# A change to a kernel

A Trainium2 kernel in raw Bass. Each change is traced through the code before it is run; then its result is given, and at the end why.

## The inputs

From the reference program:

~~~python
D_MODEL = 1024
BATCH = 1
SEQ = 512
DEPTH = 2
GRID_W = 64
CTX_LEN = 256
N_MIXERS = 3
N_MOD = 9
EPS = 1e-6
ROPE_BASE = 10000.0
D_FF = 128 * ((8 * D_MODEL + 3 * 128 - 1) // (3 * 128))
MLA_HEADS = D_MODEL // 128
MLA_NOPE = 128
MLA_ROPE = 64
MLA_V = 128
MLA_Q_RANK = 3 * D_MODEL // 8
MLA_KV_RANK = D_MODEL // 4
Q_BLOCK = 128
RET_HEADS = D_MODEL // 256
RET_DK = 256
RET_DV = 512
RET_CHUNK = 128
S5_GROUP = 16
S5_GROUPS = D_MODEL // S5_GROUP
S5_STATE = 64
S5_CHUNK = 128
DT_MIN = 1e-3
DT_MAX = 1e-1
N_MLA = (DEPTH + N_MIXERS - 1) // N_MIXERS
N_RET = (DEPTH + N_MIXERS - 2) // N_MIXERS
N_S5 = (DEPTH + N_MIXERS - 3) // N_MIXERS
kernel_name = 'hybrid_mla_retention_s5_dit'
~~~

The reference program's inputs, by name, type and shape:

~~~text
x: float32 [1, 512, 1024]
c: float32 [1, 1024]
ctx: float32 [1, 256, 1024]
c_ctx: float32 [1024]
ada_w: float32 [2, 1024, 9216]
ada_b: float32 [2, 9216]
norm_g: float32 [2, 3, 1024]
ffn_w_in: float32 [2, 2, 1024, 5632]
ffn_w_out: float32 [2, 2, 2816, 1024]
mla_w_in: float32 [1, 1024, 704]
mla_q_norm: float32 [1, 384]
mla_kv_norm: float32 [1, 256]
mla_w_uq: float32 [1, 384, 1536]
mla_w_ukv: float32 [1, 256, 2048]
mla_q_gain: float32 [1, 192]
mla_k_gain: float32 [1, 192]
mla_w_o: float32 [1, 1024, 1024]
ret_w_in: float32 [1, 1024, 6144]
ret_log1m_gamma: float32 [1, 2, 4]
ret_gn_gain: float32 [1, 2048]
ret_w_o: float32 [1, 2048, 1024]
s5_lam_re: float32 [0, 2, 64, 64]
s5_lam_im: float32 [0, 2, 64, 64]
s5_log_dt: float32 [0, 2, 64]
s5_b_re: float32 [0, 2, 64, 64, 16]
s5_b_im: float32 [0, 2, 64, 64, 16]
s5_c_re: float32 [0, 2, 64, 16, 64]
s5_c_im: float32 [0, 2, 64, 16, 64]
s5_d: float32 [0, 1024]
s5_glu_w: float32 [0, 1024, 2048]
s5_glu_b: float32 [0, 2048]
~~~

## The kernel

This version passes the check below. Parts that the changes do not touch are left out, as marked.

~~~python
from contextlib import ExitStack, contextmanager
import numpy as np
import concourse.bass as bass
from concourse import mybir
F32 = mybir.dt.float32
F32R = mybir.dt.float32r
ACT = mybir.ActivationFunctionType
ALU = mybir.AluOpType
AX_X = mybir.AxisListType.X
P = 128
D = 1024
KD = D // P
S, L = 512, 256
T = S + L
# ... lines 15 to 17 left out
N_MOD = 9
EPS = 1e-6
HEADS, NOPE, ROPE, DV = 8, 128, 64, 128
Q_RANK, KV_RANK = 384, 256
PAIRS = HEADS // 2
# ... lines 23 to 35 left out
HALVES = ((0, L), (L, L))
# ... lines 37 to 39 left out
TILES = [(0, q) for q in (4, 0, 1, 2, 3)] + [(1, q) for q in (0, 1, 2, 3, 4)]
C_BANKS = (2, 5, 6, 7, 1, 4, 0, 3)
C_ORDER = (4, 6, 0, 7, 5, 1, 2, 3)
E_BANKS = ((1, 0), (0, 0), (4, 0), (3, 0), (2, 0), (5, 0), (2, L), (5, L))
Q_HI = 3 * 384
FIRST_CTX = ((2, 0, 5, L), (6, 0, 7, L))
# ... lines 46 to 48 left out
_at = 0
for _name, _n in (("c", KD * 2), ("ada_b", 2 * N_MOD * KD), ("norm_g", 6 * KD * 2), ("q_norm", 3), ("kv_norm", 2),
                  ("qg_nope", 1), ("qg_rope", 1), ("kg_nope", 1), ("kg_rope", 1), ("gn", 16), ("log1m", 8)):
# ... lines 52 to 58 stand in the diff
        self.n, self.i, self.per = {}, None, {}
    def ahead(self, sem, n):
        k = self.n.get(sem.name, 0) + n
# ... lines 62 to 64 left out
    def next(self, sem, n=1):
        v = self.ahead(sem, n)
        self.n[sem.name] = self.n.get(sem.name, 0) + n
        return v
    @contextmanager
    def loop(self, eng, times, per):
        before = dict(self.n)
        self.per = {s.name: v for s, v in per.items()}
        with eng.Fori(0, times) as i:
            self.i = i
            yield i
        took = {k: v - before.get(k, 0) for k, v in self.n.items() if v != before.get(k, 0)}
        assert took == self.per, f"an iteration takes {took}"
        for k, v in took.items():
            self.n[k] = before.get(k, 0) + v * times
        self.i, self.per = None, {}
def build(nc, weights, ada0, ada, c_rows, vecs, consts, x_in, rope_mla, rope_ret, dist_in, out):
    with ExitStack() as ctx:
        def sb(name, shape, dt=F32, where=ctx):
            return where.enter_context(nc.sbuf_tensor(name, shape, dt))
        def sem(name):
            return ctx.enter_context(nc.semaphore(name))
        ps = ctx.enter_context(nc.psum_tensor("ps", [P, 8, 512], F32))
# ... lines 88 to 92 left out
        xn_plain = sb("xn_plain", [P, 2, KD * T])
        raw = sb("raw", [P, 2, UNIT])
        wh = sb("wh", [P, 2, UNIT], F32R)
        wl_mem = ExitStack()
        wl = sb("wl", [P, 2, UNIT], F32R, wl_mem)
        wl_mem.close()
# ... lines 99 to 107 stand in the diff
        coef = sb("coef", [P, 2, KD, 2])
        lg = sb("lg", [P, 7, 8])
        row = sb("row", [P, 3, 2, 2])
        eps = sb("eps", [P, 1])
        table = sb("table", [P, 1])
        def v(name):
            a, b = _cols[name]
            return vec[:, a:b]
# ... lines 116 to 139 left out
        pre_sq = sb("pre_sq", [P, 4, T], F32, pre_mem)
        pre_kv = sb("pre_kv", [P, 4, T], F32, pre_mem)
        pre_mem.close()
        qn = sb("qn", [P, 2, 2, T], F32R, mla_mem)
        kn = sb("kn", [P, 2, 2, T], F32R, mla_mem)
        cs = sb("cs", [P, 2, S], F32, mla_mem)
        sqb = sb("sqb", [P, T], F32, mla_mem)
        nrm = sb("nrm", [P, 3, T], F32, mla_mem)
# ... lines 148 to 159 left out
        far = sb("far", [P, DIST_W - L], F32, ret_mem)
        ret_mem.close()
        dec_flat = dec[:].rearrange("p a t -> p (a t)")
        dec_lat, dec_ctx = dec_flat[:, 0:DIST_W], dec_flat[:, DIST_W:DIST_W + 640]
        xf = [t[:].rearrange("p k t -> p (k t)") for t in (xnh, xnl)]
# ... lines 165 to 173 stand in the diff
        loaded, x_loaded = sem("loaded"), sem("x_loaded")
        raw_full = [sem(f"raw_full{s}") for s in range(2)]
        w_hi = [sem(f"w_hi{s}") for s in range(2)]
        w_ready = [sem(f"w_ready{s}") for s in range(2)]
# ... lines 178 to 186 left out
        dve_step = sem("dve_step")
# ... lines 188 to 192 left out
        y_full, y_added = sem("y_full"), sem("y_added")
        lat_full = sem("lat_full")
        item_full, item_sq, item_ms, item_std = sem("item_full"), sem("item_sq"), sem("item_ms"), sem("item_std")
# ... lines 196 to 201 stand in the diff
        wo_used, heads_full = sem("wo_used"), sem("heads_full")
        q_part, early_hi = sem("q_part"), sem("early_hi")
        o_full, o_hi, o_ready = sem("o_full"), sem("o_hi"), sem("o_ready")
# ... lines 205 to 212 left out
        def two_tiles(bank):
            return ps[:, bank, :].rearrange("p (t e) -> p t e", t=2)
# ... lines 215 to 219 left out
        def _(sp):
            c = Count()
            sp.dma_start(vec[:], vecs).then_inc(loaded, 16)
            sp.dma_start(mats[:], consts[:, 0:N_MATS]).then_inc(loaded, 16)
# ... lines 224 to 230 left out
            with c.loop(sp, (N_UNITS - 2) // 2, {w_ready[0]: 1, w_ready[1]: 1}) as i:
                for s in range(2):
                    sp.wait_ge(w_ready[s], c.next(w_ready[s]))
                    sp.dma_start(raw[:, s, :], weights[bass.ds(i * 2 + (2 + s), 1)].rearrange("u p e -> (u p) e")
                                 ).then_inc(raw_full[s], 16)
            if N_UNITS % 2:
                sp.wait_ge(w_ready[0], c.next(w_ready[0]))
# ... lines 238 to 244 left out
        def _(pool):
# ... lines 246 to 265 left out
            pool.wait_ge(item_full, 5)
            pool.dma_start(wl_plain[:, 1, UNIT - 4 * P:UNIT], consts[:, N_MATS:N_MATS + 4 * P]).then_inc(heads_full, 16)
# ... lines 268 to 274 left out
        def _(pe):
            c = Count()
            mm = nc.tensor.matmul
# ... lines 278 to 281 left out
            def w(s, a, n=P):
                return wh[:, s, a:a + n], wl[:, s, a:a + n]
            def xn(k, a, n):
                return xnh[:, k, a:a + n], xnl[:, k, a:a + n]
            def quarter_sums(bank, at, sq, n_tok, first=True, last=True, mat=ones):
                n = n_tok // 4
                for g in range(4):
                    ins = mm(ps[32 * g:32 * g + 32, bank, at:at + n], mat, sq[:, g * n:g * n + n],
                             start=first, stop=last)
                return ins
            def spread(banks, inv, n_tok, heads=False):
                n = n_tok // 4
                for g in range(4):
                    mat = quarter[:, 2 * g:2 * g + 1].to_broadcast([P, P]) if not heads else by_head[:, g, :]
# ... lines 296 to 329 left out
            def ffn(n_streams, slot, parts=STREAMS, start=False, in_quarters=False):
# ... lines 331 to 359 left out
                def start_ups():
# ... lines 361 to 368 left out
                    def ada_turn(g):
# ... lines 370 to 372 left out
                        for u in range(2):
                            for j in range(2):
                                at = 4 * u + 2 * j
# ... lines 376 to 473 left out
            def project(n_item, lhs, rhs, ks):
                for i, (t0, n) in enumerate(STREAMS):
                    for k in range(ks):
                        ins = three(ps[:, sets[n_item % 3][i], 0:n], lhs(k), rhs(k, t0, n), k == 0, k == ks - 1)
                ins.then_inc(item_full, 1)
            def item_sum(bank, at, sq, first=True, last=True, mat=ones):
                pe.wait_ge(item_sq, c.next(item_sq))
                quarter_sums(bank, at, sq, T, first, last, mat).then_inc(item_ms, 1)
            def item_spread(buf=0, heads=False):
                pe.wait_ge(item_inv, c.next(item_inv))
                spread((6, 7), inv[buf], T, heads).then_inc(item_rms, 1)
# ... lines 485 to 518 left out
            pre(4, s0, 1, 1).then_inc(item_full, 1)
# ... lines 520 to 522 left out
            pe.wait_ge(item_v, c.next(item_v, 3))
            pre(5, s0, 3, 1, range(0, 4))
            item_spread()
            pre(5, s0, 3, 1, range(4, KD)).then_inc(item_full, 1)
            pe.wait_ge(item_ready, c.next(item_ready, 3))
            slot = s1
            def scores(n, hh, q):
                if n >= 2:
                    pe.wait_ge(exp_done, c.next(exp_done))
                b = 2 * (n % 2)
                for i, (t0, n_key) in enumerate(STREAMS if q < 4 else (STREAMS[1],) * 2):
                    bank = ps[:, b + i, 0:n_key]
                    qs = slice(q * P, q * P + P) if q < 4 else slice(S + i * P, S + i * P + P)
                    ks = slice(t0, t0 + n_key)
                    three(bank, (qn[:, 0, hh, qs], qn[:, 1, hh, qs]), (kn[:, 0, hh, ks], kn[:, 1, hh, ks]), True, False)
                    mm(bank, qrr[:, hh, qs], krr[:, 1, ks], start=False, stop=False)
                    ins = mm(bank, qrr[:, hh, qs], krr[:, 0, ks], start=False, stop=True)
                ins.then_inc(s_full, 1)
            def turn(n, hh, q):
                pe.wait_ge(p_done, c.next(p_done))
                if n >= 1:
                    pe.wait_ge(pt_ready, c.next(pt_ready))
                d = 2 * (n % 2)
                if q < 4:
                    for kc in range(6):
                        if kc == 4 and n >= 1:
                            pe.wait_ge(pt_ready, c.next(pt_ready))
# ... lines 550 to 553 left out
                else:
# ... lines 555 to 559 left out
                    if n >= 1:
                        pe.wait_ge(pt_ready, c.next(pt_ready))
            def weigh(hh, part, keys=range(6)):
                bank, at = (6 + hh, L * part) if part < 2 else (7 - hh, 0)
                q0 = L * part
                if part == 2:
                    keys = (4, 5)
                for kc in keys:
                    probs = (ptc[0][:, kc - 4, :], ptc[1][:, kc - 4, :]) if part == 2 else \
                        (pt[0][:, kc, q0:q0 + L], pt[1][:, kc, q0:q0 + L])
                    ins = three(ps[:, bank, at:at + L], (vv[0][:, kc, hh * DV:hh * DV + DV], vv[1][:, kc, hh * DV:hh * DV + DV]),
# ... lines 571 to 574 left out
            def pair(first=False, last=False):
                cq = lambda k, t0, n: (cqn[:, 0, k, t0:t0 + n], cqn[:, 1, k, t0:t0 + n])
                ckv = lambda k, t0, n: (ckvn[:, 0, k, t0:t0 + n], ckvn[:, 1, k, t0:t0 + n])
                def added(n=2):
                    if not first:
# ... lines 580 to 622 stand in the diff
                        for k in range(2):
# ... lines 624 to 640 stand in the diff
                        pe.wait_ge(y_added, c.next(y_added))
                    ins = three(ps[:, O_BANKS[m % 4], :], w((s0, s1)[kk], m * P),
                                (oo[0][:, kk, 0:S], oo[1][:, kk, 0:S]), kk == 0, kk == 1)
                    if kk == 1:
# ... lines 645 to 651 stand in the diff
                        pe.wait_ge(v_ready, c.next(v_ready, 2))
                        pe.wait_ge(item_v, c.next(item_v))
                    turn(n, hh, q)
# ... lines 655 to 660 left out
                    if n == 7:
                        pe.wait_ge(o_ready, c.next(o_ready))
                        weigh(1, 0)
                    if n == 8:
                        pe.wait_ge(w_ready[s0], c.next(w_ready[s0]))
                        pe.wait_ge(o_ready, c.next(o_ready))
                        pe.wait_ge(exp_done, c.next(exp_done))
# ... lines 668 to 670 left out
                pe.wait_ge(pt_ready, c.next(pt_ready, 2))
                weigh(1, 2)
                pe.wait_ge(exp_done, c.next(exp_done))
                project_out(1, 0)
                project_out(3, 0)
                pe.wait_ge(w_ready[s1], c.next(w_ready[s1]))
                pe.wait_ge(o_ready, c.next(o_ready))
                for m, kk in tuple((m, 1) for m in range(4)) + tuple((m, kk) for m in range(4, KD) for kk in range(2)):
                    project_out(m, kk)
                pe.wait_ge(o_ready, c.next(o_ready))
                def project_ctx(m, kk, bank, col):
# ... lines 682 to 685 left out
                    if kk == 1:
                        ins.then_inc(y_full, 1)
# ... lines 688 to 704 left out
                    project_ctx(m, 1, *E_BANKS[m])
                norm_spread(0)
                for m in (2, 3, 6, 7):
# ... lines 708 to 715 stand in the diff
            slot = ffn(2, slot, in_quarters=True)
            slot = ffn(2, slot)
            s0, s1 = slot, 1 - slot
            def values(s, bank, t):
                for tc in (2 * t, 2 * t + 1):
                    at = 256 * (tc % 2)
                    for k in range(KD):
                        ins = three(ps[:, bank, at:at + 256], xn(k, tc * P, P), w(s, k * 256, 256), k == 0, k == KD - 1)
                ins.then_inc(v_full, 1)
# ... lines 725 to 730 left out
            def head(first=False, last=False):
                pe.wait_ge(w_ready[s0], c.next(w_ready[s0]))
# ... lines 733 to 740 left out
                pe.wait_ge(w_ready[s1], c.next(w_ready[s1]))
# ... lines 742 to 758 left out
                pe.wait_ge(w_ready[s0], c.next(w_ready[s0]))
# ... lines 760 to 766 left out
                pe.wait_ge(v_ready, c.next(v_ready))
                values(s0, 6, 2)
                pe.wait_ge(qk_ready, c.next(qk_ready, 2 if first else 3))
                if first:
                    pe.wait_ge(v_ready, c.next(v_ready))
# ... lines 772 to 778 left out
                pe.wait_ge(w_ready[s1], c.next(w_ready[s1]))
# ... lines 780 to 840 left out
        def _(act):
# ... lines 842 to 857 left out
            def sqrt_table():
                fn(table[:], eps[:], ACT.Sqrt)
# ... lines 860 to 865 left out
            def norm_hi(i, m, layer, k, parts=STREAMS):
                t0, n = parts[i]
                act.wait_ge(prod_done, c.next(prod_done))
                fn(xnh[:, m, t0:t0 + n], act_buf[:, m % 2, t0:t0 + n], ACT.Identity,
                   bias=mod_col(layer, 3 * k)[:, m, (t0 == S):(t0 == S) + 1]).then_inc(xn_hi, 1)
# ... lines 871 to 953 left out
            act.wait_ge(dve_step, c.next(dve_step))
            fn(c_col[:, :, 0:2], v("c").rearrange("p (k j) -> p k j", j=2), ACT.Silu).then_inc(c_set, 1)
            fn(lg[:, 0, :], v("log1m"), ACT.Exp).then_inc(lg_step, 1)
# ... lines 957 to 959 left out
            def ada_copy(g):
# ... lines 961 to 963 left out
                fn(ada_rows[:].rearrange("p u e -> p (u e)"), ps[:, 2, :], ACT.Copy).then_inc(ada0_row, 1)
# ... lines 965 to 969 left out
            def first_part(q):
# ... lines 971 to 973 left out
                fn(wh[:, 0, a:a + UNIT // 4], raw[:, 0, a:a + UNIT // 4], ACT.Copy).then_inc(w0_hi, 1)
# ... lines 975 to 995 left out
            def both(n_item):
                b = 2 * (n_item % 3)
# ... lines 998 to 1011 stand in the diff
                   ).then_inc(item_std, 1)
            def hi(dst, src, wait=item_v):
                act.wait_ge(wait, c.next(wait))
                fn(dst, src, ACT.Copy).then_inc(item_hi, 1)
            def pre_part(dst, sq, bank, part, gain=None):
                t0, n = STREAMS[part]
                if gain is None:
                    fn(dst[:, t0:t0 + n], ps[:, bank, 0:n], ACT.Copy)
                else:
                    fn(dst[:, t0:t0 + n], ps[:, bank, 0:n], ACT.Identity, scale=gain)
                return fn(sq[:, t0:t0 + n], ps[:, bank, 0:n], ACT.Square)
            dsts = [nrm[:, k, :] for k in range(3)] + [pre_kv[:, k, :] for k in (0, 1, 3)]
            sqs = [pre_sq[:, k, :] for k in (0, 1, 2, 3, 0, 1)]
            act.wait_ge(lat_full, c.next(lat_full))
            pre_part(dsts[0], sqs[0], 0, 0)
            act.wait_ge(item_full, c.next(item_full))
            split_hi(s0)
            pre_part(dsts[1], sqs[1], 1, 0)
            for item in range(2):
                pre_part(dsts[item], sqs[item], 4 + item, 1).then_inc(item_sq, 1)
            for item in (2, 3):
                act.wait_ge(item_full, c.next(item_full))
                pre_part(dsts[item], sqs[item], item, 0)
                pre_part(dsts[item], sqs[item], 4 + item, 1).then_inc(item_sq, 1)
            split_hi(s1, 3 * 384)
            root(Q_RANK, 4, 0, 3)
            for k in range(3):
                hi(cqn[:, 0, k, :], nrm[:, k, :])
            act.wait_ge(item_full, c.next(item_full))
            pre_part(dsts[4], sqs[4], 0, 0)
            pre_part(dsts[4], sqs[4], 1, 1).then_inc(item_sq, 1)
            root(KV_RANK, 5, 0, 2)
            act.wait_ge(item_full, c.next(item_full))
            pre_part(dsts[5], sqs[5], 2, 0, v("kg_rope"))
            pre_part(dsts[5], sqs[5], 3, 1, v("kg_rope")).then_inc(item_sq, 1)
            split_hi(s0, 1024)
            for k in range(2):
                hi(ckvn[:, 0, k, :], pre_kv[:, k, :])
            root(2 * ROPE, 4, 0, buf=1)
            slot = s1
# ... lines 1052 to 1064 stand in the diff
                    act.wait_ge(pt_full, c.next(pt_full))
                    fn(pt[0][:, 0:4, q * P:q * P + P], ps[:, 4, :].rearrange("p (k q) -> p k q", k=4), ACT.Copy).then_inc(pt_hi, 1)
                    act.wait_ge(pt_full, c.next(pt_full))
                    fn(pt[0][:, 4:6, q * P:q * P + P], ps[:, 5, 0:256].rearrange("p (k q) -> p k q", k=2), ACT.Copy).then_inc(pt_hi, 1)
                else:
                    act.wait_ge(pt_full, c.next(pt_full, 2))
                    fn(ptc[0], ps[:, 4, :].rearrange("p (k q) -> p k q", k=2), ACT.Copy).then_inc(pt_hi, 2)
            def attended(hh, context):
                act.wait_ge(o_full, c.next(o_full))
                t0, n = STREAMS[context]
                bank = 7 if hh != context else 6
# ... lines 1076 to 1104 stand in the diff
                for n, (hh, q) in enumerate(TILES):
                    turned(n, hh, q)
# ... lines 1107 to 1113 stand in the diff
                    if n == 6:
                        attended(0, 0)
                attended(1, 0)
# ... lines 1117 to 1119 left out
                    return
                act.wait_ge(wo_used, c.next(wo_used))
                split_hi(s0, Q_HI)
# ... lines 1123 to 1129 stand in the diff
            pair(last=True)
            slot = ffn(2, slot, (1, 0), load_c=True)
            def part(wait, done, dst, src):
                act.wait_ge(wait, c.next(wait))
                fn(dst, src, ACT.Copy).then_inc(done, 1)
# ... lines 1135 to 1141 left out
            def at(n):
                return slice(n, n + 1) if isinstance(n, int) else bass.ds(n, 1)
            def head(i, last=False):
                lgf, nlgb = lg[:, 1, at(i)], lg[:, 2, at(i + RET_HEADS)]
                def ctx_keys():
                    act.wait_ge(qk_full, c.next(qk_full))
                    fn(rk[:, 0, 0, S:T], ps[:, 4, 0:L], ACT.Copy)
                    fn(rk[:, 0, 1, S:T], ps[:, 5, 0:L], ACT.Copy).then_inc(qk_hi, 1)
                def rows(kind):
                    for j in range(2):
                        part(qk_val, qk_hi, kind(j), rt[:, j, :])
                def value(t):
                    bank = 0 if first and t == 1 else 6 + t % 2
                    part(v_full, v_hi, rv[:, 0, 2 * t:2 * t + 2, :], two_tiles(bank))
# ... lines 1156 to 1167 left out
                fn(far[:], dist[:, L:DIST_W], ACT.Exp, bias=lg[:, 6, at(i + RET_HEADS)], scale=nlgb).then_inc(dec_exp, 1)
# ... lines 1169 to 1189 left out
                for j in range(4):
# ... lines 1191 to 1194 left out
                    fn(rt[:, (j - 1) % 2, :] if j else rrs[:], dec[:, j, :], ACT.Square).then_inc(vsq_done, 1)
# ... lines 1196 to 1226 left out
        def _(dve):
            c = Count()
            tt, ts, stt = nc.vector.tensor_tensor, nc.vector.tensor_scalar, nc.vector.scalar_tensor_tensor
# ... lines 1230 to 1232 left out
            def step(ins):
                ins.then_inc(dve_step, 1)
                dve.wait_ge(dve_step, c.next(dve_step))
            def ada_unit(s, half):
                dve.wait_ge(ada_full[s], c.next(ada_full[s], 16))
                for t in range(2):
                    w = adaw[:, s, t * D:t * D + D]
                    for j, prod in enumerate((ada_prod[:, t, :], w)):
                        ins = nc.vector.tensor_tensor_reduce(
                            out=prod, in0=w, in1=c_act[:, j, :], scale=1.0, scalar=0.0, op0=ALU.mult, op1=ALU.add,
                            accum_out=ada_sum[:, 2 * half + t, j:j + 1])
                ins.then_inc(ada_used, 1)
                dve.wait_ge(ada_used, c.next(ada_used))
            def ada_out(half, unit, n):
                b0 = _cols["ada_b"][0]
                at = slice(2 * unit, 2 * unit + n) if isinstance(unit, int) else bass.ds(2 * unit, n)
                bias = vec[:, b0:b0 + 2 * N_MOD * KD].rearrange("p (k j) -> p k j", j=1)[:, at, :]
# ... lines 1250 to 1256 left out
            def ada_quarter(s, q):
# ... lines 1258 to 1261 left out
                ins = nc.vector.tensor_tensor_reduce(
                    out=(ada_prod[:, t, :], w)[j], in0=w, in1=c_act[:, j, :], scale=1.0, scalar=0.0, op0=ALU.mult, op1=ALU.add,
                    accum_out=ada_sum[:, 4 + t, j:j + 1])
# ... lines 1265 to 1365 left out
            def ffn(n_streams, slot, after=None, ada_first=None, ada_early=False, last=False, between=None):
# ... lines 1367 to 1393 left out
                at = ada_first
# ... lines 1395 to 1457 left out
            def ada_first(g):
# ... lines 1459 to 1461 left out
                bias = vec[:, b0:b0 + 2 * KD].rearrange("p (w k j) -> p w k j", w=2, j=1)[:, :, 2 * g:2 * g + 2, :]
# ... lines 1463 to 1480 left out
            for g in range(KD // 2):
# ... lines 1482 to 1484 left out
                for m in (2 * g, 2 * g + 1):
                    stt(out=act_buf[:, m % 2, 0:S], in0=h[:, m, 0:S], scalar=coef[:, 0, m, 0:1], in1=ps[:, 6, :],
                        op0=ALU.mult, op1=ALU.mult).then_inc(prod_done, 1)
                for m in (2 * g, 2 * g + 1):
                    dve.wait_ge(xn_hi, c.next(xn_hi))
                    stt(out=xnl[:, m, 0:S], in0=act_buf[:, m % 2, 0:S], scalar=shift[:, m, 0:1],
                        in1=xnh[:, m, 0:S].bitcast(F32), op0=ALU.add, op1=ALU.subtract).then_inc(xn_ready, 1)
# ... lines 1492 to 1502 left out
            gate_cols = {n: v(n) for n in ("q_norm", "kv_norm", "qg_nope", "qg_rope", "kg_nope", "kg_rope")}
            def inverse(buf=0):
                dve.wait_ge(item_std, c.next(item_std))
                nc.vector.reciprocal(inv[buf], inv[buf]).then_inc(item_inv, 1)
            spread_row = ps[:, 6:8, :].rearrange("p b t -> p (b t)")[:, 0:T]
            def scaled(row, gain, spread=True):
                if spread:
                    dve.wait_ge(item_rms, c.next(item_rms))
                if gain is None:
                    dve.wait_ge(item_rot, c.next(item_rot))
                    ins = tt(row, row, spread_row, ALU.mult)
                else:
                    ins = stt(out=row, in0=row, scalar=gain, in1=spread_row, op0=ALU.mult, op1=ALU.mult)
                ins.then_inc(item_v, 1)
            def lo(dst, hi_part, src):
                dve.wait_ge(item_hi, c.next(item_hi))
                tt(dst, src, hi_part.bitcast(F32), ALU.subtract).then_inc(item_ready, 1)
            def rotated(rope, bank):
                dve.wait_ge(item_swapped, c.next(item_swapped))
                tt(rope[:, 0:S], rope[:, 0:S], cs[:, 0, :], ALU.mult)
                step(tt(ps[:, bank, :], ps[:, bank, :], cs[:, 1, :], ALU.mult))
                tt(rope[:, 0:S], rope[:, 0:S], ps[:, bank, :], ALU.add).then_inc(item_rot, 1)
# ... lines 1525 to 1533 left out
            inverse()
            g = gate_cols["kv_norm"]
            for k in range(3):
                if k < 2:
                    scaled(pre_kv[:, k, :], g[:, k:k + 1], k == 0)
                if k == 1:
                    split_lo(s0, 1024)
                if k:
                    lo(ckvn[:, 1, k - 1, :], ckvn[:, 0, k - 1, :], pre_kv[:, k - 1, :])
            inverse(1)
            slot = s1
            def maximum(n, hh, q):
                dve.wait_ge(s_full, c.next(s_full))
                b = n % 2
                if q < 4:
# ... lines 1549 to 1555 stand in the diff
                step(nc.vector.reciprocal(row[:, 2, b, 0:parts], row[:, 1, b, 0:parts]))
                for i in range(parts):
                    at = (2 * b + i) * P
                    ins = ts(nrm[:, 2, at:at + P], ident, row[:, 2, b, i:i + 1], None, ALU.mult)
                ins.then_inc(p_done, 1)
            def turned(n, hh, q):
                if q < 4:
                    for k0, k1 in ((0, 4), (4, 6)):
                        dve.wait_ge(pt_hi, c.next(pt_hi))
                        tt(pt[1][:, k0:k1, q * P:q * P + P], ps[:, 4 + k0 // 4, 0:(k1 - k0) * P].rearrange(
                            "p (k q) -> p k q", q=P), pt[0][:, k0:k1, q * P:q * P + P].bitcast(F32), ALU.subtract
                           ).then_inc(pt_ready, 1)
                else:
                    dve.wait_ge(pt_hi, c.next(pt_hi, 2))
                    tt(ptc[1], ps[:, 4, :].rearrange("p (k q) -> p k q", k=2), ptc[0].bitcast(F32), ALU.subtract).then_inc(pt_ready, 2)
            def attended(hh, context):
                dve.wait_ge(o_hi, c.next(o_hi))
                t0, n = STREAMS[context]
                bank = 7 if hh != context else 6
                tt(oo[1][:, hh, t0:t0 + n], ps[:, bank, 0:n], oo[0][:, hh, t0:t0 + n].bitcast(F32),
# ... lines 1576 to 1617 stand in the diff
                    if n + 1 < len(TILES):
# ... lines 1619 to 1625 stand in the diff
                        attended(0, 1)
                    if n == 6:
# ... lines 1628 to 1633 left out
                for m in range(KD):
                    add_part(m, STREAMS[0], O_BANKS[m % 4])
                for n, m in enumerate(C_ORDER):
# ... lines 1637 to 1650 stand in the diff
            def rotate(b):
                cos, sin = cr[:, 0, :], cr[:, 1, :]
                tt(rt[:, 0, :], ps[:, b, :], cos, ALU.mult)
                step(tt(rt[:, 2, :], ps[:, b + 1, :], sin, ALU.mult))
                tt(rt[:, 0, :], rt[:, 0, :], rt[:, 2, :], ALU.subtract).then_inc(qk_val, 1)
                step(tt(rt[:, 1, :], ps[:, b + 1, :], cos, ALU.mult))
                step(tt(rt[:, 2, :], ps[:, b, :], sin, ALU.mult))
                tt(rt[:, 1, :], rt[:, 1, :], rt[:, 2, :], ALU.add).then_inc(qk_val, 1)
            def query(s):
# ... lines 1660 to 1662 left out
                for j in range(2):
                    dve.wait_ge(qk_hi, c.next(qk_hi))
                    ins = tt(rq[:, 1, j, :], rt[:, j, :], rq[:, 0, j, :].bitcast(F32), ALU.subtract)
# ... lines 1666 to 1673 left out
            def at(n):
                return slice(n, n + 1) if isinstance(n, int) else bass.ds(n, 1)
            def head(i, last=False):
# ... lines 1677 to 1691 left out
                def value(t, bank):
                    dve.wait_ge(v_hi, c.next(v_hi))
                    tt(rv[:, 1, 2 * t:2 * t + 2, :], two_tiles(bank), rv[:, 0, 2 * t:2 * t + 2, :].bitcast(F32),
                       ALU.subtract).then_inc(v_ready, 1)
# ... lines 1696 to 1702 left out
                stt(out=dec_lat, in0=dist[:], scalar=lgf, in1=dec_lat, op0=ALU.mult, op1=ALU.min).then_inc(dec_done, 1)
# ... lines 1704 to 1755 left out
                for j in range(5):
                    if j < 4:
# ... lines 1758 to 1760 left out
                        tt(dec[:, j, :], dec[:, j, :], rt[:, 1 + j % 2, :], ALU.mult).then_inc(g_val, 1)
# ... lines 1762 to 1801 left out
def _mla_units(w_in, w_uq, w_ukv, w_o):
# ... lines 1803 to 1806 left out
    for p in range(PAIRS):
        a, b = 2 * p, 2 * p + 1
        q = np.concatenate([uq[:, a, :NOPE], uq[:, b, :NOPE], uq[:, a, NOPE:], uq[:, b, NOPE:]], 1)
        kv = np.concatenate([ukv[:, a, :NOPE], ukv[:, b, :NOPE], ukv[:, a, NOPE:], ukv[:, b, NOPE:]], 1)
# ... lines 1811 to 1821 left out
    return order
def _angles(pos, dim):
    inv = (np.float32(10000.0) ** (-np.arange(0, dim, 2, dtype=np.float32) / np.float32(dim))).astype(np.float32)
# ... lines 1825 to 1839 stand in the diff
    a_row, a_col = _angles(pos // 64, 32), _angles(pos % 64, 32)
    ang = np.concatenate([a_row, a_row, a_col, a_col], 1).T
    sign = np.where((np.arange(64) & 16) == 0, -1.0, 1.0).astype(np.float32)[:, None]
# ... lines 1843 to 1847 left out
    return mats, rope, ret, dist
def kernel(**inputs):
# ... lines 1850 to 1876 left out
    mats, rope, ret, dist = _tables()
# ... lines 1878 to 1886 left out
~~~

## The check

Each version is built for the chip and then run in the instruction-level simulator with its race detector on. The run must end, and the outputs must be finite and agree with the reference within bounds. A version can fail by a data race, a semaphore race, a deadlock, NaN or inf, wrong values, a read of memory that it has not written, or a refusal by the build. The simulator fills memory that was never written with NaN and refuses most reads of bytes that still belong to an earlier tile. The race detector takes semaphore waits and drains, with what follows from them, as order. Queue order serves between TensorE's matmuls and transposes, except in the row-tile case below; on another engine it does not order a compute instruction's write after an earlier compute instruction's read, whatever the distance. It also counts as data races, when nothing orders them, two engines on one PSUM bank and 32-partition quadrant, reads included; two matmuls from different row tiles of one tiling mode into one bank and quadrant; and two Pool instructions in which different Q7 cores both read or both write the same 16 partitions, the cores being counted from each operand's start partition. A wait on an engine's compute instruction covers its earlier compute instructions. Most reads of SBUF or PSUM bytes last written under another tensor's name are refused, padding included.

## Change 1, to the kernel above

~~~diff
--- before.py
+++ after.py
@@ -52,7 +52,7 @@
     _cols[_name] = (_at, _at + _n)
     _at += _n
 N_VEC = _at
-N_MATS = 2 * P + 74
+N_MATS = 2 * P + 108
 DIST_W = 896
 class Count:
     def __init__(self):
@@ -99,9 +99,11 @@
         wl_plain = sb("wl_plain", [P, 2, UNIT])
         mats = sb("mats", [P, N_MATS])
         swap, ident = mats[:, 0:P], mats[:, P:2 * P]
-        ones, ones64 = mats[:, 2 * P:2 * P + 32], mats[:, 2 * P + 32:2 * P + 64]
-        pick = mats[:, 2 * P + 64:2 * P + 66]
-        quarter = mats[:, 2 * P + 66:N_MATS]
+        ones, ones64 = mats[:, 2 * P:2 * P + 32], mats[:, 2 * P + 64:2 * P + 96]
+        of_head = mats[:, 2 * P + 16:2 * P + 48], mats[:, 2 * P + 32:2 * P + 64]
+        pick = mats[:, 2 * P + 96:2 * P + 98]
+        quarter = mats[:, 2 * P + 98:2 * P + 106]
+        next_quarter = mats[:, 2 * P + 100:2 * P + 108]
         by_head = wl_plain[:, 1, UNIT - 4 * P:UNIT].rearrange("p (g m) -> p g m", g=4)
         vec = sb("vec", [P, N_VEC])
         mods = sb("mods", [P, 2 * N_MOD * KD, 2])
@@ -165,9 +167,12 @@
         pt = [t[:, 0:3072].rearrange("p (k q) -> p k q", k=6) for t in xf]
         vv = [t[:, 3072:4608].rearrange("p (k e) -> p k e", k=6) for t in xf]
         ptc = [t[:, 0, UNIT - 512:UNIT].rearrange("p (k q) -> p k q", k=2) for t in (wh, wl)]
-        item_rows = [xn_plain[:, i, a:a + T] for i, a in ((0, 0), (0, T), (0, 2 * T), (1, 5376), (0, 5376))]
+        item_rows = [xn_plain[:, i, a:a + T] for i, a in ((0, 0), (0, 2 * T), (0, 5376))]
         item_sqs = [xn_plain[:, 1, a:a + T] for a in (0, T)]
         inv = (irms[:], nrm[:, 2, 512:512 + T // 4])
+        q_std = nrm[:, 0, 0:T // 4]
+        q_inv = nrm[:, 2, 704:728]
+        Q_AT = (0, 8, 18, 4, 12, 22)
         def p_row(n):
             return (nrm[:, 0, :], sqb[:], nrm[:, 1, :])[n % 3]
         oo = [t[:, 4608:6144].rearrange("p (j t) -> p j t", j=2) for t in xf]
@@ -196,6 +201,7 @@
         item_inv, item_rms = sem("item_inv"), sem("item_rms")
         item_v, item_swapped, item_rot = sem("item_v"), sem("item_swapped"), sem("item_rot")
         item_hi, item_ready = sem("item_hi"), sem("item_ready")
+        q_std_done, q_turned = sem("q_std_done"), sem("q_turned")
         v_full, v_hi, v_ready = sem("v_full"), sem("v_hi"), sem("v_ready")
         s_full, max_done, exp_done, p_done = sem("s_full"), sem("max_done"), sem("exp_done"), sem("p_done")
         pt_full, pt_hi, pt_ready = sem("pt_full"), sem("pt_hi"), sem("pt_ready")
@@ -580,43 +586,19 @@
                         pe.wait_ge(y_added, c.next(y_added, n))
                 def turned_half(rope, bank):
                     mm(ps[:, bank, :], swap, rope[:, 0:S], start=True, stop=True).then_inc(item_swapped, 1)
-                if first:
-                    pe.wait_ge(w_ready[s0], c.next(w_ready[s0]))
-                else:
-                    pe.wait_ge(q_part, c.next(q_part))
-                added()
-                project(0, lambda k: w(s0, k * 384 + 256), cq, 3)
-                if first:
-                    item_sum(4, 0, pre_sq[:, 1, :])
-                    turned_half(pre_kv[:, 3, :], 5)
-                else:
-                    pe.wait_ge(w_ready[s0], c.next(w_ready[s0]))
-                added()
-                project(1, lambda k: w(s0, k * 384), cq, 3)
-                item_sum(1, L, item_sqs[0], mat=ones64)
-                turned_half(item_rows[0], 0)
-                if first:
-                    pe.wait_ge(item_v, c.next(item_v, 2))
-                    item_spread(1)
-                    pe.wait_ge(item_rot, c.next(item_rot))
-                added()
-                pe.wait_ge(w_ready[s1], c.next(w_ready[s1]))
-                project(2, lambda k: w(s1, k * 512), ckv, 2)
-                item_sum(3, L, item_sqs[1])
-                if first:
-                    pe.wait_ge(item_v, c.next(item_v))
-                    pe.wait_ge(heads_full, 16)
-                added()
-                item_spread(0, heads=True)
-                pe.wait_ge(item_rot, c.next(item_rot))
-                project(3, lambda k: w(s0, k * 384 + 128), cq, 3)
-                item_sum(5, L, item_sqs[0])
-                pe.wait_ge(item_v, c.next(item_v))
-                item_spread(1)
-                project(4, lambda k: w(s1, k * 512 + P), ckv, 2)
-                item_sum(1, L, item_sqs[1])
-                pe.wait_ge(item_v, c.next(item_v))
-                item_spread(0)
+                def head_sums(hh):
+                    pe.wait_ge(item_sq, c.next(item_sq))
+                    ins = quarter_sums(7, L, item_sqs[hh], T, hh == 0, hh == 1, of_head[hh])
+                    if hh:
+                        ins.then_inc(item_ms, 1)
+                def turned_std():
+                    pe.wait_ge(q_std_done, c.next(q_std_done))
+                    for rows, at, cols, mat in ((slice(0, P), 0, slice(0, P), quarter),
+                                                (slice(0, 64), 8, slice(P, P + 64), quarter),
+                                                (slice(64, P), 8, slice(0, 64), next_quarter),
+                                                (slice(0, P), 16, slice(64, 64 + P), quarter)):
+                        ins = mm(ps[rows, 7, 448 + at:456 + at], q_std[:, cols], mat, start=True, stop=True)
+                    ins.then_inc(q_turned, 1)
                 def value(t):
                     for tc in (2 * t, 2 * t + 1):
                         at = 256 * (tc % 2)
@@ -624,17 +606,52 @@
                             ins = three(ps[:, 4 + t % 2, at:at + 256], ckv(k, tc * P, P), w(s1, k * 512 + 256, 256),
                                         k == 0, k == 1)
                     ins.then_inc(v_full, 1)
+                if first:
+                    pe.wait_ge(w_ready[s0], c.next(w_ready[s0]))
+                else:
+                    pe.wait_ge(q_part, c.next(q_part))
+                added()
+                project(0, lambda k: w(s0, k * 384), cq, 3)
+                if first:
+                    item_sum(4, 0, pre_sq[:, 1, :])
+                    turned_half(pre_kv[:, 3, :], 5)
+                else:
+                    pe.wait_ge(w_ready[s0], c.next(w_ready[s0]))
+                added()
+                project(1, lambda k: w(s0, k * 384 + 128), cq, 3)
+                if first:
+                    pe.wait_ge(item_v, c.next(item_v, 2))
+                    item_spread(1)
+                    pe.wait_ge(item_rot, c.next(item_rot))
+                    pe.wait_ge(item_v, c.next(item_v))
+                added(4)
+                head_sums(0)
+                project(2, lambda k: w(s0, k * 384 + 256), cq, 3)
+                head_sums(1)
+                pe.wait_ge(w_ready[s1], c.next(w_ready[s1]))
+                pe.wait_ge(item_ready, c.next(item_ready, 3 if first else 1))
+                project(3, lambda k: w(s1, k * 512), ckv, 2)
+                item_sum(5, L, item_sqs[0], mat=ones64)
+                turned_half(item_rows[0], 4)
+                pe.wait_ge(item_ready, c.next(item_ready))
+                project(4, lambda k: w(s1, k * 512 + P), ckv, 2)
+                turned_std()
+                item_sum(1, L, item_sqs[1])
+                pe.wait_ge(item_rot, c.next(item_rot))
                 value(0)
+                if first:
+                    pe.wait_ge(heads_full, 16)
+                item_spread(0, heads=True)
                 item_sum(3, L, item_sqs[0])
+                value(1)
                 pe.wait_ge(item_v, c.next(item_v))
                 item_spread(1)
-                value(1)
                 pe.wait_ge(v_ready, c.next(v_ready))
                 value(2)
-                pe.wait_ge(item_ready, c.next(item_ready, 4 if first else 3))
-                scores(0, *TILES[0])
                 pe.wait_ge(item_v, c.next(item_v))
                 item_spread(0)
+                pe.wait_ge(item_ready, c.next(item_ready, 3 if first else 2))
+                scores(0, *TILES[0])
                 scores(1, *TILES[1])
                 def project_out(m, kk):
                     if kk == 0 and m >= 4:
@@ -645,7 +662,7 @@
                         ins.then_inc(y_full, 1)
                 for n, (hh, q) in enumerate(TILES):
                     if n == 3:
-                        pe.wait_ge(item_ready, c.next(item_ready, 2))
+                        pe.wait_ge(item_ready, c.next(item_ready))
                     if n + 2 < len(TILES):
                         scores(n + 2, *TILES[n + 2])
                     if n == 0:
@@ -708,8 +725,8 @@
                     project_ctx(m, 1, *E_BANKS[m])
                 c.next(y_added, KD)
             pair(first=True)
-            with c.loop(pe, PAIRS - 2, {w_ready[0]: 2, w_ready[1]: 2, q_part: 1, item_v: 5, item_sq: 5, item_inv: 5,
-                                        item_ready: 5, item_rot: 1, v_ready: 3, exp_done: 10, p_done: 10, pt_ready: 20, o_ready: 4,
+            with c.loop(pe, PAIRS - 2, {w_ready[0]: 2, w_ready[1]: 2, q_part: 1, item_v: 3, item_sq: 5, item_inv: 3,
+                                        item_ready: 5, item_rot: 1, q_std_done: 1, v_ready: 3, exp_done: 10, p_done: 10, pt_ready: 20, o_ready: 4,
                                         y_added: 16}):
                 pair()
             pair(last=True)
@@ -998,14 +1015,17 @@
                 return ps[:, b:b + 2, :].rearrange("p b t -> p (b t)")[:, 0:T]
             def take(n_item, between=None):
                 act.wait_ge(item_full, c.next(item_full))
-                fn(item_sqs[n_item % 2], both(n_item), ACT.Square)
+                ins = fn(item_sqs[n_item % 2], both(n_item), ACT.Square)
+                if n_item < 2:
+                    ins.then_inc(item_sq, 1)
                 if between is not None:
                     root(*between)
-                if n_item:
-                    ins = fn(item_rows[n_item], both(n_item), ACT.Copy)
+                if n_item < 2:
+                    fn(qn[:, 0, n_item, :], both(n_item), ACT.Identity, scale=v("qg_nope")).then_inc(item_hi, 1)
+                elif n_item == 2:
+                    fn(item_rows[0], both(n_item), ACT.Identity, scale=v("qg_rope")).then_inc(item_sq, 1)
                 else:
-                    ins = fn(item_rows[n_item], both(n_item), ACT.Identity, scale=v("qg_rope"))
-                ins.then_inc(item_sq, 1)
+                    fn(item_rows[n_item - 2], both(n_item), ACT.Copy).then_inc(item_sq, 1)
             def root(dim, bank, at=L, n_ms=1, buf=0):
                 act.wait_ge(item_ms, c.next(item_ms, n_ms))
                 fn(inv[buf], ps[:, bank, at:at + T // 4], ACT.Sqrt, bias=eps[:, 0:1], scale=1.0 / dim
@@ -1052,13 +1072,12 @@
             def exponent(n, hh, q):
                 act.wait_ge(max_done, c.next(max_done))
                 b = n % 2
-                if q < 4:
-                    flat = ps[:, 2 * b:2 * b + 2, :].rearrange("p b t -> p (b t)")
-                    ins = fn(p_row(n), flat[:, 0:T], ACT.Exp, bias=row[:, 0, b, 0:1], accum_out=row[:, 1, b, 0:1])
-                else:
-                    for i in range(2):
-                        ins = fn(p_row(n)[:, L * i:L * i + L], ps[:, 2 * b + i, 0:L], ACT.Exp, bias=row[:, 0, b, i:i + 1],
-                                 accum_out=row[:, 1, b, i:i + 1])
+                for i in range(1 if q < 4 else 2):
+                    at = Q_AT[q + i] + hh
+                    src = ps[:, 2 * b:2 * b + 2, :].rearrange("p b t -> p (b t)")[:, 0:T] if q < 4 else ps[:, 2 * b + i, 0:L]
+                    n_key = T if q < 4 else L
+                    ins = fn(p_row(n)[:, L * i:L * i + n_key], src, ACT.Exp, bias=row[:, 0, b, i:i + 1], scale=q_inv[:, at:at + 1],
+                             accum_out=row[:, 1, b, i:i + 1])
                 ins.then_inc(exp_done, 1)
             def turned(n, hh, q):
                 if q < 4:
@@ -1076,29 +1095,30 @@
                 fn(oo[0][:, hh, t0:t0 + n], ps[:, bank, 0:n], ACT.Copy).then_inc(o_hi, 1)
             s0, s1 = slot, 1 - slot
             def pair(first=False, last=False):
+                if not first:
+                    sqrt_table()
                 take(0)
                 take(1)
-                root(ROPE, 1)
-                take(2, (NOPE, 3, L, 1, 1))
                 if first:
                     hi(krr[:, 0, :], pre_kv[:, 3, :])
+                take(2)
+                act.wait_ge(item_ms, c.next(item_ms))
+                fn(q_std, ps[:, 7, L:L + T // 4], ACT.Sqrt, bias=eps[:, 0:1], scale=1.0 / NOPE).then_inc(q_std_done, 1)
+                take(3, (ROPE, 5))
+                take(4, (NOPE, 1, L, 1, 1))
+                def value(t):
+                    act.wait_ge(v_full, c.next(v_full))
+                    fn(vv[0][:, 2 * t:2 * t + 2, :], two_tiles(4 + t % 2), ACT.Copy).then_inc(v_hi, 1)
+                value(0)
+                root(NOPE, 3)
                 act.wait_ge(item_v, c.next(item_v))
                 for hh in range(2):
                     own = slice(ROPE * hh, ROPE * hh + ROPE)
                     ins = fn(qrr[own, hh, :], item_rows[0][own], ACT.Copy)
                 ins.then_inc(item_hi, 1)
-                take(3, (NOPE, 5))
-                hi(qn[:, 0, 0, :], item_rows[1])
-                take(4, (NOPE, 1, L, 1, 1))
-                hi(kn[:, 0, 0, :], item_rows[2])
-                def value(t):
-                    act.wait_ge(v_full, c.next(v_full))
-                    fn(vv[0][:, 2 * t:2 * t + 2, :], two_tiles(4 + t % 2), ACT.Copy).then_inc(v_hi, 1)
-                value(0)
-                root(NOPE, 3)
+                value(1)
                 split_hi(s0, 1024)
-                value(1)
-                hi(qn[:, 0, 1, :], item_rows[3])
+                hi(kn[:, 0, 0, :], item_rows[1])
                 value(2)
                 exponent(0, *TILES[0])
                 exponent(1, *TILES[1])
@@ -1107,7 +1127,7 @@
                     if n + 2 < len(TILES):
                         exponent(n + 2, *TILES[n + 2])
                     if n == 0:
-                        hi(kn[:, 0, 1, :], item_rows[4])
+                        hi(kn[:, 0, 1, :], item_rows[2])
                     if n == 2:
                         attended(0, 1)
                         split_hi(s1, 1024)
@@ -1123,7 +1143,7 @@
                 act.wait_ge(y_full, c.next(y_full, 2 * KD))
                 split_hi(s1, 1024)
             pair(first=True)
-            with c.loop(act, PAIRS - 2, {item_full: 5, item_ms: 5, item_v: 5, v_full: 3, max_done: 10,
+            with c.loop(act, PAIRS - 2, {item_full: 5, item_ms: 4, item_v: 3, v_full: 3, max_done: 10,
                                          pt_full: 20, o_full: 4, wo_used: 1, y_full: 16, raw_full[0]: 32, raw_full[1]: 32}):
                 pair()
             c.next(y_added, 2 * KD * (PAIRS - 1))
@@ -1549,7 +1569,11 @@
                     out_, in_ = row[:, 0, b, 0:1], ps[:, 2 * b:2 * b + 2, :].rearrange("p b t -> p (b t)")[:, 0:T]
                 else:
                     out_, in_ = row[:, 0, b, :], ps[:, 2 * b:2 * b + 2, 0:L]
-                nc.vector.tensor_reduce(out_, in_, AX_X, ALU.max, negate=True).then_inc(max_done, 1)
+                step(nc.vector.tensor_reduce(out_, in_, AX_X, ALU.max, negate=True))
+                for i in range(1 if q < 4 else 2):
+                    at = Q_AT[q + i] + hh
+                    ins = tt(row[:, 0, b, i:i + 1], row[:, 0, b, i:i + 1], q_inv[:, at:at + 1], ALU.mult)
+                ins.then_inc(max_done, 1)
             def diagonal(n, hh, q):
                 dve.wait_ge(exp_done, c.next(exp_done))
                 b, parts = n % 2, 1 if q < 4 else 2
@@ -1576,42 +1600,46 @@
                    ALU.subtract).then_inc(o_ready, 1)
             s0, s1 = slot, 1 - slot
             def pair(first=False, last=False):
+                def query_lo(hh):
+                    dve.wait_ge(item_hi, c.next(item_hi))
+                    flat = ps[:, 2 * hh:2 * hh + 2, :].rearrange("p b t -> p (b t)")[:, 0:T]
+                    stt(out=qn[:, 1, hh, :], in0=flat, scalar=gate_cols["qg_nope"], in1=qn[:, 0, hh, :].bitcast(F32),
+                        op0=ALU.mult, op1=ALU.subtract).then_inc(item_ready, 1)
+                def value(t):
+                    dve.wait_ge(v_hi, c.next(v_hi))
+                    tt(vv[1][:, 2 * t:2 * t + 2, :], two_tiles(4 + t % 2), vv[0][:, 2 * t:2 * t + 2, :].bitcast(F32),
+                       ALU.subtract).then_inc(v_ready, 1)
                 if first:
                     dve.wait_ge(tab_full, 16)
                     rotated(pre_kv[:, 3, :], 5)
-                inverse()
-                rotated(item_rows[0], 0)
-                if first:
                     scaled(pre_kv[:, 3, :], None)
-                scaled(item_rows[0], None)
-                inverse(1)
+                query_lo(0)
+                query_lo(1)
                 if first:
                     lo(krr[:, 1, :], krr[:, 0, :], pre_kv[:, 3, :])
+                rotated(item_rows[0], 4)
+                dve.wait_ge(item_std, c.next(item_std))
+                nc.vector.reciprocal(inv[0], inv[0])
+                dve.wait_ge(q_turned, c.next(q_turned))
+                step(nc.vector.reciprocal(q_inv, ps[:, 7, 448:472]))
+                tt(inv[0], inv[0], q_std, ALU.mult).then_inc(item_inv, 1)
+                inverse(1)
+                value(0)
+                scaled(item_rows[0], None)
+                inverse()
                 dve.wait_ge(item_hi, c.next(item_hi))
                 for hh in range(2):
                     own, other = (slice(ROPE * g, ROPE * g + ROPE) for g in (hh, 1 - hh))
                     ins = tt(qrr[other, hh, :], item_rows[0][own], qrr[own, hh, :].bitcast(F32), ALU.subtract)
                 ins.then_inc(item_ready, 1)
-                scaled(item_rows[1], gate_cols["qg_nope"])
-                inverse()
-                lo(qn[:, 1, 0, :], qn[:, 0, 0, :], item_rows[1])
-                inverse(1)
+                scaled(item_rows[1], gate_cols["kg_nope"])
+                value(1)
+                lo(kn[:, 1, 0, :], kn[:, 0, 0, :], item_rows[1])
+                value(2)
                 scaled(item_rows[2], gate_cols["kg_nope"])
-                def value(t):
-                    dve.wait_ge(v_hi, c.next(v_hi))
-                    tt(vv[1][:, 2 * t:2 * t + 2, :], two_tiles(4 + t % 2), vv[0][:, 2 * t:2 * t + 2, :].bitcast(F32),
-                       ALU.subtract).then_inc(v_ready, 1)
-                lo(kn[:, 1, 0, :], kn[:, 0, 0, :], item_rows[2])
-                value(0)
-                scaled(item_rows[3], gate_cols["qg_nope"])
-                inverse()
-                value(1)
-                lo(qn[:, 1, 1, :], qn[:, 0, 1, :], item_rows[3])
-                value(2)
                 maximum(0, *TILES[0])
-                scaled(item_rows[4], gate_cols["kg_nope"])
+                maximum(1, *TILES[1])
                 diagonal(0, *TILES[0])
-                maximum(1, *TILES[1])
                 for n, (hh, q) in enumerate(TILES):
                     if n + 2 < len(TILES):
                         maximum(n + 2, *TILES[n + 2])
@@ -1619,7 +1647,7 @@
                         diagonal(n + 1, *TILES[n + 1])
                     turned(n, hh, q)
                     if n == 0:
-                        lo(kn[:, 1, 1, :], kn[:, 0, 1, :], item_rows[4])
+                        lo(kn[:, 1, 1, :], kn[:, 0, 1, :], item_rows[2])
                     if n in (1, 3):
                         split_lo((s0, s1)[n // 2], 1024)
                     if n == 2:
@@ -1637,14 +1665,14 @@
                     add_part(m, STREAMS[1], C_BANKS[m])
                     if n == 1:
                         dve.wait_ge(w_hi[s0], c.next(w_hi[s0]))
-                        for a, b, done in ((256, 384, q_part), (0, 256, w_ready[s0])):
+                        for a, b, done in ((0, 128, q_part), (128, 384, w_ready[s0])):
                             of = [t[:, s0, 0:Q_HI].rearrange("p (k e) -> p k e", k=3)[:, :, a:b] for t in (wl, raw, wh)]
                             tt(of[0], of[1], of[2].bitcast(F32), ALU.subtract).then_inc(done, 1)
                 split_lo(s1, 1024)
             pair(first=True)
-            with c.loop(dve, PAIRS - 2, {item_std: 5, item_hi: 5, item_swapped: 1, v_hi: 3, s_full: 10, exp_done: 10,
-                                         pt_hi: 20, o_hi: 4, y_full: 16, item_rot: 1, w_hi[0]: 2, w_hi[1]: 2, item_rms: 5,
-                                         dve_step: 1 + 10}):
+            with c.loop(dve, PAIRS - 2, {item_std: 3, item_hi: 5, item_swapped: 1, v_hi: 3, s_full: 10, exp_done: 10,
+                                         pt_hi: 20, o_hi: 4, y_full: 16, item_rot: 1, w_hi[0]: 2, w_hi[1]: 2, item_rms: 3,
+                                         q_turned: 1, dve_step: 2 + 20}):
                 pair()
             pair(last=True)
             slot = ffn(2, slot, (1, 0), ADA_1, True)
@@ -1825,15 +1853,17 @@
     return pos.astype(np.float32)[:, None] * inv[None, :]
 def _tables():
     mats = np.zeros((P, N_MATS + 4 * P), np.float32)
-    mats[:, 2 * P:2 * P + 32] = 1.0
-    mats[:64, 2 * P + 32:2 * P + 48] = mats[64:, 2 * P + 48:2 * P + 64] = 1.0
+    mats[:, 2 * P:2 * P + 32] = mats[:, 2 * P + 48:2 * P + 64] = 1.0
+    mats[:64, 2 * P + 64:2 * P + 80] = mats[64:, 2 * P + 80:2 * P + 96] = 1.0
     for p in range(P):
         mats[p ^ 16, p] = 1.0
         mats[p, P + p] = 1.0
         if p % 32 < 2:
-            mats[p, 2 * P + 64 + p % 32] = 1.0
+            mats[p, 2 * P + 96 + p % 32] = 1.0
         if p % 16 == 0:
-            mats[p, 2 * P + 66 + p // 16] = 1.0
+            mats[p, 2 * P + 98 + p // 16] = 1.0
+            if p < 32:
+                mats[p, 2 * P + 106 + p // 16] = 1.0
             at = N_MATS + P * (p // 32) + 64 * (p % 32 // 16)
             mats[p, at:at + 64] = 1.0
     pos = np.arange(S)
~~~

### Trace

1. The hunks in order.
- `N_MATS` grows by 34 columns. `ones64`, `pick` and `quarter` move; `of_head` and `next_quarter` are new.
- `item_rows` shrinks to three. `q_std` (nrm row 0, 0:192), `q_inv` (nrm row 2, 704:728) and `Q_AT` are new.
- Semaphores `q_std_done` and `q_turned` are added.
- PE: `head_sums` and `turned_std` use bank 7; projections, sums, spreads and values are reordered; the waits on `item_ready` and the loop counts change.
- ACT: `take` writes `qn` hi directly, `exponent` scales by `q_inv`, and `pair` is reordered with an added `sqrt_table()`.
- DVE: `maximum` multiplies by `q_inv`, `query_lo` is new, `pair` is reordered, the `q_part` slices change, and `_tables` fills the new columns.

2. Constants. `of_head[0]` is columns 16:48 (16 ones, then 32:48 zero); `of_head[1]` is 32:64 (16 zeros, 16 ones). Head hh of quarter g therefore lands on partitions 32g+16hh to +15. `ones64` gives the same layout for the rope sums. `next_quarter` is 100:108: `quarter` columns 2..7, then 106 and 107, set for p=0 and p=16. It is the cyclic shift by one quarter. `by_head` starts at `N_MATS` in both the table and the DMA.

3. Does `Q_AT` pick the right token? The first matmul gives out[t, j] = q_std[16j, t], with token 192g+t and j=2g+hh. Tile 0 is column 0. Tile 3 (384..511) is g=2, column 4. Tile 1 takes t=128..191 of g=0 on rows 0:64 and g=1 on rows 64:128 through `next_quarter`, column 8. The half at 512 is column 12 likewise. With `slice(64, 192)`, tile 2 (256..383) is g=1, column 16+2=18, and the half at 640 is g=3, column 22. All match `Q_AT = (0, 8, 18, 4, 12, 22)`. All 24 columns are written on 128 rows before the reciprocal.

4. Algebra. `exponent` computes exp(s·q_inv + bias), and `maximum` makes bias = -max·q_inv with q_inv positive. The rope part gets inv·q_std, so the common factor q_inv restores both halves. In `maximum`, `step(...)` orders the reduce before the in-place `tt`.

5. Bank 7 accumulation. `head_sums(0)` starts and `head_sums(1)` stops; between them only `project(2)` runs, in banks 4 and 5. By the PSUM page of the Trainium skill a start clears bits for its bank and quadrants, so nothing disturbs the group. The sums fill 256:448 and the turned values 448:472, disjoint. `turned_std` waits `q_std_done`, by which time ACT has read the sums.

6. Can `head_sums` collide with a reader of bank 7? In the first pair DVE's `scaled(pre_kv[:, 3, :], None)` reads banks 6 and 7; PE waits `item_v` for 2 and then 1 more, which is that scaling. In later pairs `added(2)`, `added(2)`, `added(4)` follow `C_ORDER`: banks 1,0, then 2,3, then 4,5,6,7. The total is still 8.

7. Projection banks. Items 0..4 use pairs 0/1, 2/3, 4/5, 0/1, 2/3. DVE `query_lo(0)` reads 0/1 and `query_lo(1)` reads 2/3. In the first pair two `ckvn` lows are outstanding, so 3 on `item_ready` covers them plus `query_lo(0)`; the next 1 is `query_lo(1)`, before `project(4)`. Then 3 (krr, qrr, kn) or 2, and 1 at n == 3. A middle pair totals 1+1+2+1=5, as declared.

8. Does writing `qn` early hit `pre_sq`, whose memory it may reuse? `take(0)` fills qn[0][0] after the `item_full` of `project(0)`, behind PE's last read of `pre_sq[0]`. `take(1)` fills qn[0][1] after `project(1)`, which PE issues after `item_sum(4, 0, pre_sq[:, 1, :])`. TensorE matmuls complete in program order, as the PSUM page of the Trainium skill states, so both overwrites are ordered.

9. Square buffers. `take(2)` rewrites `item_sqs[0]` after `project(2)`, which follows `head_sums(0)`. `take(3)` rewrites slot 1 after `project(3)`, behind `head_sums(1)`. `take(4)` rewrites slot 0 behind `item_sum(5, ...)`.

10. `q_std` shares nrm row 0 with `p_row(0)` and `p_row(9)`. PE's `turn(9)` precedes the next `project(0)`, whose `item_full` ACT waits on. The new `exponent(0)` waits `max_done`, after DVE's product and, through `q_turned`, after the PE reads. `q_inv` starts where inv[1] ends (512+192=704), and diagonals stop at 512. Old `q_inv` readers on ACT are covered by the tenth `exp_done` that DVE waited.

11. DVE's reciprocal of inv[0] has no step, but the next `step(nc.vector.reciprocal(q_inv, ...))` waits a later DVE instruction, covering it before `tt(inv[0], inv[0], q_std, ...)`. That product's `item_inv` also holds back the spread into bank 7 until the PSUM read is done. ACT's next write of inv[0] waits the `item_ms` of `item_sum(3, ...)`, behind the heads spread.

12. Banks 4 and 5. `turned_half(item_rows[0], 4)` follows the item 2 `item_sq`; `value(0)` waits `item_rot` after DVE's bank 4 work. `value(1)` on bank 5 follows the `item_inv` that depends on ACT's root there. `value(2)` waits the first `v_ready`. `scores(0)` and `scores(1)` follow the final `item_inv`, so the sums in banks 1 and 3 are consumed.

13. Deadlock walk. ACT `take(3)` needs the sum of item 2, whose `item_sq` exists. DVE reaches item_inv 1, then `inverse(1)` from `take(4)`, then `value(0)`. ACT's root on bank 3 needs PE's `item_sum(3, ...)`, behind the heads spread, already enabled. DVE `scaled(item_rows[1], ...)` needs PE's second spread, enabled by `item_v` 1. The third spread needs `item_v` 2 and ACT's root, both earlier. No cycle forms. `maximum(1)` needs `scores(1)`, which has no `exp_done` wait at n < 2.

14. Loop counts. PE: item_v 2 here plus 1 in the tile loop = 3, item_sq 2+3 = 5, item_inv 3, q_std_done 1. ACT: item_ms 4, item_v 3. DVE: item_std 3, item_hi 2+1+1+1 = 5, item_rms 3, dve_step 2+20. Each equals its dictionary.

15. Weights. `project(0)` now reads columns 0:128, and DVE signals `q_part` after (0, 128). `project(1)` comes after `w_ready[s0]`. `heads_full` still precedes the heads spread. Operands: `stt` in `query_lo` takes one PSUM tensor, `turned_std` is fp32 on both sides, and its 64-row outputs start at 0 and 64 with full contraction rows.

16. Space grows by 136 bytes per partition and two semaphores; the totals are in left-out lines. No fault stands. The riskiest access is the bank 7 and `q_std` reuse, closed by `q_std_done`, `q_turned` and the `item_inv` on the `tt`. The forecast is that the version passes.

Verdict before the run: it passes the check (chance of passing: 85 in 100).

### Result

The version passed the check. It also gave the right result on a Trainium2 chip.

## Why change 1 passed

A near version failed with a data race:

~~~text
PsumBankConflict: PSUM bank conflict (core 0): PE WRITE(ps) and the earlier DVE READ(ps) both use PSUM bank 7, partitions 0-31, and nothing orders them: the earlier instruction is DVE instruction #631 and engine PE is only synchronized with DVE instructions through #630.
Prior Instruction I-11223 : DVE Reciprocal wait:S[q_turned]>=1 out=[dt.float32@nrm_set+2240:[[2304, 128], [1, 24]]] in=[dt.float32@ps_set+4032:[[4096, 128], [1, 24]]]  update:S[dve_step]++1
[cut]
~~~

From that version to this one:

~~~diff
--- before.py
+++ after.py
@@ -1620,8 +1620,8 @@
                 rotated(item_rows[0], 4)
                 dve.wait_ge(item_std, c.next(item_std))
-                step(nc.vector.reciprocal(inv[0], inv[0]))
-                tt(inv[0], inv[0], q_std, ALU.mult).then_inc(item_inv, 1)
+                nc.vector.reciprocal(inv[0], inv[0])
                 dve.wait_ge(q_turned, c.next(q_turned))
                 step(nc.vector.reciprocal(q_inv, ps[:, 7, 448:472]))
+                tt(inv[0], inv[0], q_std, ALU.mult).then_inc(item_inv, 1)
                 inverse(1)
                 value(0)
@@ -1673,5 +1673,5 @@
             with c.loop(dve, PAIRS - 2, {item_std: 3, item_hi: 5, item_swapped: 1, v_hi: 3, s_full: 10, exp_done: 10,
                                          pt_hi: 20, o_hi: 4, y_full: 16, item_rot: 1, w_hi[0]: 2, w_hi[1]: 2, item_rms: 3,
-                                         q_turned: 1, dve_step: 3 + 20}):
+                                         q_turned: 1, dve_step: 2 + 20}):
                 pair()
             pair(last=True)
~~~

The weakest place is bank 7, where DVE reads the turned roots with `step(nc.vector.reciprocal(q_inv, ps[:, 7, 448:472]))`. PE soon writes banks 6 and 7 in `item_spread(0, heads=True)`, after waiting only for `item_inv`.

In this version `tt(inv[0], inv[0], q_std, ALU.mult).then_inc(item_inv, 1)` comes after that read. By the check's rule, a wait on an engine's compute instruction covers its earlier compute instructions, so the spread is ordered behind the read.

The near version raised `item_inv` from the same product, but placed it before `dve.wait_ge(q_turned, ...)` and the read. Its message puts the reader at `ps_set+4032` = 7·512 + 448, 24 columns wide, with output at `nrm_set+2240` = 2·768 + 704, which is `q_inv`. That read is DVE #631, and PE is synchronised only through #630, likely the product. The PE write is not named; it is likely the heads spread.

The move also keeps `inv[0]` safe without its own step. The `step` on the `q_inv` reciprocal waits on a later DVE instruction, so it covers the in-place reciprocal before the product reads it. The Trainium skill's PSUM page makes two engines on one bank and quadrant a hardware error as well, reads included.

The trace in hindsight. Step 11 decided the case: it names the product's `item_inv` as what holds the spread off bank 7 until the PSUM read is done, and the unstepped reciprocal as covered by the next `step`. The near version's message confirms the first point. Recounted and right: the six `Q_AT` columns, 136 bytes, `dve_step` 2 + 20, `item_hi` 5, PE `item_sq` 2 + 3, ACT `item_ms` 4.

Step 8 rested on a guess that `qn` overlies `pre_sq`, since part of that layout is left out. It did not treat the writes of `qn[:, 1, ...]` by `query_lo`. Step 7 took PE's banks from `both`, as the `sets` line is left out. Step 16 left the space total open. The pass settles these doubts for the check, and the chip result came out right.

To carry over. When a DVE read of PSUM is added near a bank that PE will overwrite, find the semaphore PE waits on before that write, and where DVE raises it, check that the DVE instruction raising it is a compute instruction or a drain issued after the read, or is the read itself.
